# A change to a kernel

A Trainium2 kernel in raw Bass. Each change is traced through the code before it is run; then its result is given, and at the end why.

## The inputs

From the reference program:

~~~python
D_MODEL = 1024
BATCH = 1
SEQ = 256
DEPTH = 1
SB_HEADS = 8
SB_HEAD_DIM = 64
MLA_HEADS = 8
QK_NOPE_DIM = 64
QK_ROPE_DIM = 32
V_HEAD_DIM = 64
Q_LORA_RANK = 256
KV_LORA_RANK = 128
SB_WIDTH = SB_HEADS * SB_HEAD_DIM
MLA_WIDTH = MLA_HEADS * V_HEAD_DIM
D_MIX = SB_WIDTH + MLA_WIDTH
IN_COLS = 3 * SB_WIDTH + Q_LORA_RANK + KV_LORA_RANK + QK_ROPE_DIM
D_FF = 2816
CONV_WIDTH = 3
PLE_DIM = 256
Q_BLOCK = 128
ROPE_THETA = 10000.0
NORM_EPS = 1e-6
MAX_POS_OFFSET = 4096
CHUNK = 64
D_MIX_2 = D_MODEL
C_CONV = D_MIX_2 // 4
CONV_WIDTH_2 = 31
N_HEADS = 8
HEAD_DIM = 64
D_ATT = N_HEADS * HEAD_DIM
D_Q_LAT = 256
D_KV_LAT = 128
IDX_HEADS = 8
IDX_DIM = 64
TOPK_MAX = 256
C_POOL = D_MIX_2 // 4
POOL_WINDOWS = (2, 4, 8, 16)
POOL_GROUP = C_POOL // 4
N_GROUPS = 4
EXPERTS_PER_GROUP = 8
N_EXPERTS = N_GROUPS * EXPERTS_PER_GROUP
D_EXPERT = 512
MOE_BLOCK = 128
EPS = 1e-6
IN_SPLITS = (C_CONV, C_CONV, D_Q_LAT, D_KV_LAT, IDX_HEADS * IDX_DIM, IDX_DIM, IDX_HEADS, C_POOL)
def setup_inputs(seed=0):
    out = dict(first_inputs(seed))
    for name, value in second_inputs(seed + 1).items():
        if name != "x":
            out[name + "_2"] = value
    return out
def setup_inputs(seed=0):
    import zlib
    import numpy as np
    out = dict(_drawn_inputs(seed))
    spreads = {}
    factors = {'conv_b': 6.183,
     'g_ple_gate': 5.526,
     'b_ple_gate': 8.0,
     'norm1_g_2': 8.0,
     'conv_b_2': 52.749,
     'conv_ln_g_2': 8.0,
     'conv_ln_b_2': 50.986,
     'q_norm_g_2': 8.0,
     'kv_norm_g_2': 8.0,
     'w_uq_2': 3.159,
     'w_uk_2': 3.061,
     'pool_scale_2': 5.623,
     'norm2_g_2': 5.33,
     'router_g_b_2': 8.0,
     'router_e_b_2': 8.0}
    for name, (base, spread) in spreads.items():
        noise = np.random.default_rng([zlib.crc32(name.encode()), seed]).standard_normal(out[name].shape)
        drawn = base * np.exp(spread * noise) if base else spread * noise
        out[name] = __import__('jax').numpy.asarray(drawn.astype(out[name].dtype))
    for name, factor in factors.items():
        out[name] = (out[name] * factor).astype(out[name].dtype)
    return out
~~~

## The kernel

This version passes the check below. Parts that the changes do not touch are left out, as marked.

~~~python
import math
import itertools
import concourse.bass as bass
from concourse import mybir
from contextlib import ExitStack
import numpy as np
F32 = mybir.dt.float32
F32R = mybir.dt.float32r
I32 = mybir.dt.int32
ALU = mybir.AluOpType
ACT = mybir.ActivationFunctionType
AX = mybir.AxisListType
S = 256
# ... lines 14 to 59 left out
    def then_inc(self, signal, *key):
        signal.value += signal.step
        signal.at[key[0] if len(key) == 1 else key] = signal.value
        if self.ins is not None:
            self.ins.then_inc(signal.sem, signal.step)
        return (signal.sem, signal.value)
class Program:
# ... lines 67 to 69 left out
    def wait_ge(self, *marks):
        for mark in marks:
            if mark is None:
                continue
            sem, value = mark
            if value > self.passed.get(id(sem), 0):
                self.passed[id(sem)] = value
                if self.e is not None:
                    self.e.wait_ge(sem, value)
    def matmul(self, o, l, r, start, stop):
        return Issue(self.e and self.e.matmul(o, l, r, start=start, stop=stop, skip_group_check=True))
# ... lines 81 to 84 left out
    def copy(self, o, i, scale=1.0):
        return Issue(self.e and self.e.activation(o, i, ACT.Copy, scale=scale))
# ... lines 87 to 90 left out
    def tensor_tensor(self, o, a, b, op):
        return Issue(self.e and self.e.tensor_tensor(o, a, b, op))
# ... lines 93 to 106 left out
    def reduce(self, o, i, op):
        return Issue(self.e and self.e.tensor_reduce(o, i, AX.X, op))
# ... lines 109 to 113 left out
def build(nc, A, out):
    with ExitStack() as ctx:
# ... lines 116 to 129 left out
        yT = sb("yT", [128, 2048])
        with nc.sbuf_tensor("fr", [128, 17408], F32R) as fr:
            pass
        ar = sb("ar", [128, 17408])
# ... lines 134 to 138 left out
        misc = sb("misc", [128, 304])
        ps = ctx.enter_context(nc.psum_tensor("ps", [128, 8, 512], F32))
# ... lines 141 to 147 left out
        pe_mod, act_mod, dve_mod, pool_mod = signals("mod")
        pe_soft, act_soft, dve_soft, pool_soft = signals("soft")
# ... lines 150 to 154 left out
        pe_in2, act_in2, dve_in2, pool_in2 = signals("in2")
        pe_conv, act_conv, dve_conv, pool_conv = signals("conv")
        pe_out2, act_out2, dve_out2, pool_out2 = signals("out2")
# ... lines 158 to 171 left out
        def loaded(name, j, half=0):
            return ring_in[PLACE[name, j]][name, j, half]
        def col(name, k=0, n=1):
            o = COL[name][0] + k
            return cols[:, o:o + n]
# ... lines 177 to 179 left out
        def tile(buf, k, o=0):
            return buf[:, o + k * S:o + (k + 1) * S]
        def bank(b, lo=0, hi=512):
            return ps[:, b, lo:hi]
        def half(b, m):
            return ps[:, b, m * S:m * S + S]
        def wide(ap, n):
            return ap.rearrange("p (o t) -> p o t", o=1).broadcast_to([128, n, ap.shape[1]])
        def by(ap, n):
            return ap.rearrange("p (n t) -> p n t", t=n)
# ... lines 190 to 195 left out
        ident, ntri, ones = cn("ident"), cn("ntri"), cn("ones")
# ... lines 197 to 208 left out
        cmv = by(cm, 128)[:, 0:3:2, :]
        rcol, silu_c, mod, small = misc[:, 4:6], misc[:, 8:16], misc[:, 256:304], misc[:, 16:48]
# ... lines 211 to 230 left out
        partial, fac, mt, dg = misc[:, 56:60], misc[:, 72:78], yT, rb[:, 0, :]
# ... lines 232 to 234 left out
        def conv_place(j, part_):
            o = 1024 * (j % 2) + 512 * part_
            return yT[:, o:o + 512]
# ... lines 238 to 247 left out
        up, cacc, ctmp, qi, kiT, wiT = 0, 576, 1088, 1600, 2624, 2880
        cqn, ckvn, qu, qabs, vd, score = 3136, 3648, 3904, 4928, 6976, 8000
        rel, work, madd, p2, p4, p8, p16 = 8384, 9920, 10304, 10688, 11232, 11776, 12048
        pu, pmx, sA2, wT2, rwo, pwo = 12320, 12864, 13376, 14912, 16448, 16736
        UQ, UK, UV, RW = 0, 1024, 2048, 2560
        ut = misc[:, 128:256]
        upad = ar[:, up:up + 572].rearrange("p (c t) -> p c t", t=286)
        sig = ar[:, ctmp:ctmp + 512]
        acc = [ar[:, cacc + S * c:cacc + S * c + S] for c in range(2)]
        ki, wit, wi = ar[:, kiT:kiT + S], ar[64:72, wiT:wiT + S], misc[:, 80:96]
        sc, wk, ma = ar[:, score:score + 384], ar[:, work:work + 384], ar[:, madd:madd + 384]
        far = ar[0:64, score:score + 384].rearrange("p (c t) -> p c t", t=64)[:, 1:6:4, :]
        m8 = misc[:, 96:112]
        SPANS = ((0, 128, 0), (128, 384, 1))
        puv = ar[:, pu:pu + 544].rearrange("p (c t) -> p c t", t=272)
        mu, cvec = rb[:, 0, :], ar[:, cacc:cacc + 512]
        rw, pw = ar[:, rwo:rwo + 288], ar[:, pwo:pwo + 256]
        rw3 = rw.rearrange("p (k n) -> p k n", n=36)
# ... lines 266 to 272 stand in the diff
        sums = ar[:, 768:1024]
        TOKB = (2, 3, 4, 5)
        YB = (4, 5, 6, 7)
        def pview(o, c):
            return ar[:, o:o + 272 * c].rearrange("p (c t) -> p c t", t=272)
# ... lines 278 to 287 left out
        low, mxc = misc[:, 16:48], misc[:, 80:81]
        assert taken[0] <= 512
        rk = 1
        def bc(m, n):
            return m.broadcast_to([128, 2, n])
        def four(ap):
            return ap.rearrange("p j (g e) -> p j g e", e=8)
        def over_eight(ap):
            return ap.rearrange("p j (g o) -> p j g o", o=1).broadcast_to([128, 2, 4, 8])
        def fours(ap):
            return ap.rearrange("p (e o) -> p e o", o=1).broadcast_to([128, 4, 32])
# ... lines 299 to 309 left out
        part8, whole = misc[:, 16:32], misc[:, 32:38]
# ... lines 311 to 324 left out
        def expert_in(j):
            if j in more:
                return landed[f"again{j}" if j > 11 else f"more{j}"]["all"]
            return loaded("exps", j, int(j in (12, 13)))
# ... lines 329 to 334 left out
        def tensor(pe):
# ... lines 336 to 342 left out
            def turned_over(b, r):
                for j in range(2):
                    t = pe.matmul(bank(b, 128 * j, 128 * j + 128), r[:, j:j + 1].broadcast_to([128, 128]), ident, True, True)
                return t
# ... lines 347 to 437 left out
            for k in range(8):
# ... lines 439 to 452 left out
                if k == 3:
                    pe.wait_ge(act_lat["sq", 0])
                    for n in range(2):
                        t = pe.matmul(half(4, 0), ones, tile(sq, n), n == 0, n == 1)
                    t.then_inc(pe_lat, "norm", 0)
                    pe.wait_ge(act_lat["sq", 1])
                    pe.matmul(half(5, 0), ones, tile(sq, 0, 1024), True, True).then_inc(pe_lat, "norm", 1)
            stick_scores(2, act_stick["w", 0])
            stick_scores(3, act_stick["w", 1])
            for i in range(2):
                pe.wait_ge(pool_stick["w", i], act_lat["v", 1])
                weighted(i, pair(wT, i), vS, 6).then_inc(pe_stick, "values", i)
            for i in range(4):
                b = (4, 5, OB[1], OB[0])[i]
                pe.wait_ge(loaded("wqkv", 0), *((act_lat["root", 0], act_lat["root", 1]), (), (act_lat["v", 0],), (act_stick["o", 0],))[i])
# ... lines 468 to 485 left out
            for i in range(2, 4):
                pe.wait_ge(pool_stick["w", i], dve_lat["qm", 2])
                weighted(i, pair(wT, i), vS, 7).then_inc(pe_stick, "values", i)
# ... lines 489 to 491 left out
                    pe.matmul(ps[:, b + par, 0:128], ar[rows, q(par):q(par) + 128], ar[rows, k(par):k(par) + 128], True, True)
                    t = pe.matmul(ps[:, b + par, 128:384], ar[rows, q(par) + 128:q(par) + 256], ar[rows, k(par):k(par) + 256], True, True)
                t.then_inc(pe_soft, kind, "scores", i)
            def mla_scores(i):
                pe.wait_ge(act_lat["qm", 3], dve_lat["qm", 3], act_lat["km", 3], pool_lat["kr"],
# ... lines 497 to 503 stand in the diff
                pe.wait_ge(dve_soft[kind, "shares", i])
                for par in range(2):
                    for n, lo in ((0, 0), (1, 128), (2, 256)):
                        x = sbuf[:, par * 384 + lo:par * 384 + lo + 128]
                        t = pe.transpose(ps[:, b + par, n * 128:n * 128 + 128], x, ident)
                t.then_inc(pe_soft, kind, "turn", i)
            def values(kind, i, pbuf, v, *ready):
                pe.wait_ge(act_soft[kind, "turned", i], *ready)
                weighted(i, pbuf, v, OB[i // 2]).then_inc(pe_soft, kind, "values", i)
            mla_s, mla_p = (yT[:, 0:768], yT[:, 768:1536]), (ar[:, pA:pA + 768], sq[:, 1280:2048])
# ... lines 514 to 525 left out
            pe.matmul(half(7, 1), ones, sd[:, 0, :], True, True).then_inc(pe_wo, "total", 0)
            mla_scores(3)
            values("mla", 0, mla_p[0], vm, dve_lat["vm", 1], dve_lat["qm", 3])
            values("mla", 1, mla_p[1], vm)
# ... lines 530 to 533 left out
            values("mla", 2, mla_p[0], vm, act_wo["root", 0])
            mod_slot(6)
            values("mla", 3, mla_p[1], vm)
# ... lines 537 to 546 left out
            pe.wait_ge(act_soft["mla", "turned", 3])
            for n in range(2):
                for j in range(2):
                    out_products(j, n, range(4))
                    if (j, n) == (0, 0):
                        pe.wait_ge(dve_mod["mod", 0])
                        column_sums(5, [(tile(sq, k), act_wo["osq", k // 2]) for k in range(4)]).then_inc(pe_wo, "sums", 1)
                        pe.wait_ge(act_wo["sums", 1])
                        pe.matmul(half(5, 1), ones, sd[:, 1, :], True, True).then_inc(pe_wo, "total", 1)
# ... lines 556 to 616 left out
            def embed(j, n, *free):
                pe.wait_ge(loaded("wple", 0), landed["p"]["all"], *free)
# ... lines 619 to 652 left out
            turned_over(3, misc[:, 126:128]).then_inc(pe_joint, "ple", "over")
            mod_slot(11)
            pe.wait_ge(loaded("win2", 0), dve_gate["z", 0, 1], dve_gate["z", 1, 1])
            for k in range(8):
                pe.wait_ge(act_in2["h", k])
                for m in range(4):
                    t = pe.matmul(half(m // 2, m % 2), slot("win2", 0)[:, 512 * k + 128 * m:512 * k + 128 * m + 128], tile(hT, k),
                                  k == 0 and m % 2 == 0, k == 7)
            t.then_inc(pe_in2, "glu")
            mod_total(2, act_gate["e", 0, 1])
            def projected(o, j, step, lo, n=128):
                for k in range(8):
                    t = pe.matmul(o, slot("win2", j)[:, step * k + lo:step * k + lo + n], tile(hT, k), k == 0, k == 7)
                return t
            for j in range(2):
# ... lines 668 to 682 stand in the diff
                    t = pe.matmul(ps[:, b + par, 128:384], ar[rows, m + 128:m + 256], ki[rows, 0:256], True, True)
                t.then_inc(pe_in2, "scores", i)
            def column_root_sums(b, n, at):
                for j in range(2):
                    for k in range(n):
                        o = at + k * S + 128 * j
                        t = pe.matmul(ps[:, b, j:j + 1], sq[:, o:o + 128], ones[:, 0:1], j == 0 and k == 0, k == n - 1)
                return t
            for j in range(2):
                t = projected(half(4, j), 2, 512, 128 + 128 * j)
            t.then_inc(pe_conv, "cq")
            projected(half(6, 0), 2, 512, 384).then_inc(pe_conv, "ckv")
            for j in range(2):
                pe.wait_ge(loaded("win2", 3))
                t = projected(half(7, j), 3, 256, 128 * j)
                if j == 0:
                    pe.wait_ge(act_conv["sq", 0], act_in2["wi"])
                    column_root_sums(5, 2, 0).then_inc(pe_conv, "norm", 0)
                    pe.wait_ge(act_conv["sq", 1], act_in2["relu", 2])
                    column_root_sums(0, 1, 512).then_inc(pe_conv, "norm", 1)
            t.then_inc(pe_conv, "pool")
            pe.wait_ge(dve_conv["r", 0], act_conv["root", 0])
# ... lines 705 to 713 stand in the diff
                pe.wait_ge(loaded("wsm2", 0), act_conv["ckv"])
                for n in range(2):
                    for k in range(2):
                        pe.wait_ge(dve_conv["cq", k])
                        o = UQ + k * 512 + 256 * j + 128 * n
# ... lines 719 to 725 stand in the diff
                for par in range(2):
                    h = 2 * i + par
                    t = pe.matmul(half(b, par), slot("wsm2", 0)[:, UK + 128 * h:UK + 128 * h + 128], tile(ar, i, qu), True, True)
                    t.then_inc(pe_conv, "qa", i, par)
            for j in range(2):
                pe.wait_ge(act_conv["qa", j], dve_conv["ckv"])
# ... lines 732 to 738 stand in the diff
                              tile(yT, kk), b not in started, last)
                started.add(b)
                return t
            def mix_parts(i, ks):
                for n in range(2):
                    for k in ks:
                        mix_product(half(4 + i, n), 4 + i, i, k, n, False)
# ... lines 746 to 773 stand in the diff
            pe.wait_ge(loaded("wout2", 1))
            for kk in (0, 1, 6, 7, 2, 3):
                mix_product(bank(6, 0, S), 6, 2, kk, 0, False)
            def wout2_tile(k, ks):
                b, o = place[k]
                for kk in ks:
                    t = mix_product(bank(b, o, o + S), b, k // 2, kk, k % 2, kk == ks[-1])
                t.then_inc(pe_out2, "tile", k)
            def tile_logits(k):
                pe.wait_ge(dve_out2["x", k])
# ... lines 784 to 786 left out
                t.then_inc(pe_out2, "logits", k)
            pe.wait_ge(act_out2["at", 1])
            for k in range(4):
                wout2_tile(k, (4, 5))
            pe.wait_ge(pool_conv["rwg"])
# ... lines 792 to 812 left out
            pe.wait_ge(dve_out2["squares"])
            for j in range(2):
                t = pe.matmul(ps[:, ST, S + j:S + j + 1], sums[:, 128 * j:128 * j + 128], ones[:, 0:1], True, True)
# ... lines 816 to 820 left out
            pe.wait_ge(dve_route["M"], act_route["root"])
            pe.matmul(ps[:, rk, 0:64], ut, M.rearrange("p j n -> p (j n)"), True, False)
            pe.matmul(ps[:, rk, 32:64], ones, M[:, 0, :], False, True).then_inc(pe_route, "rank")
            def gather(g, n):
                b = 2 + n
                pe.wait_ge(dve_exp["chosen", g, 1], dve_exp["y", g - 1 if n or g == 1 else g - 2, n], act_exp["row", 1, 0] if g == 4 and n == 0 else None)
                for c in range(4):
                    k = 4 * n + c
                    for j in range(2):
                        t = pe.matmul(ps[:, b, 128 * c:128 * c + 128], yT[:, 1024 * j + 128 * k:1024 * j + 128 * k + 128],
# ... lines 831 to 934 left out
        def scalar(act):
            def row_root(o, i, dim):
                return act.activation(o, i, ACT.Sqrt, bias=eps, scale=1.0 / dim)
# ... lines 938 to 1033 left out
            def turned(kind, i, p):
# ... lines 1035 to 1146 left out
            for i, (f, n) in enumerate(DOWN_ORDER):
# ... lines 1148 to 1151 left out
                if (f, n) == (8, 1):
                    act.activation(misc[:, 2:3], eps, ACT.Sqrt).then_inc(act_down, "tables")
# ... lines 1154 to 1163 left out
            def gate_rounded(n, k):
                src, hi, _ = gate_part(n, k)
                act.wait_ge(loaded("wgate", n), pe_gate[1, 0, k] if n else pe_down[21, 1, 1])
                act.copy(hi, src).then_inc(act_gate, "hi", n, k)
            def gate_input(k):
                act.wait_ge(dve_joint["ffn", "x", k])
                act.copy(tile(fr, k, GX[0]), tile(xT, k), col("g_ple_gate", k)).then_inc(act_gate, "x_hi", k)
# ... lines 1171 to 1190 left out
            for n in range(2):
                for j in range(2):
# ... lines 1193 to 1196 left out
                    if n and j:
                        act.activation(misc[:, 2:3], eps, ACT.Sqrt).then_inc(act_gate, "tables")
# ... lines 1199 to 1204 left out
            for k in range(8):
                act.wait_ge(dve_in2["h", k])
                act.activation(tile(hT, k), tile(hT, k), ACT.Identity, bias=mod[:, k:k + 1]).then_inc(act_in2, "h", k)
            act.wait_ge(pe_in2["glu"])
            act.activation(sig, bank(1), ACT.Sigmoid).then_inc(act_in2, "gate")
# ... lines 1210 to 1219 stand in the diff
                act.wait_ge(pe_in2["scores", i], dve_in2["weighed", i - 2] if i > 1 else None)
                act.activation(as2(ar[:, rel + 768 * (i % 2):rel + 768 * (i % 2) + 768]), two(2 * (i % 2)), ACT.Relu).then_inc(act_in2, "relu", i)
            act.wait_ge(pe_conv["cq"])
            t = act.copy(yT[:, 0:512], bank(4)).then_inc(act_conv, "cq")
            act.wait_ge(t)
            act.activation(sq[:, 0:512], yT[:, 0:512], ACT.Square).then_inc(act_conv, "sq", 0)
            act.wait_ge(pe_conv["ckv"])
            t = act.copy(yT[:, 512:768], half(6, 0)).then_inc(act_conv, "ckv")
            act.wait_ge(t)
            act.activation(sq[:, 512:768], yT[:, 512:768], ACT.Square).then_inc(act_conv, "sq", 1)
            for i, (b, dim, c) in enumerate(((5, 256, 116), (0, 128, 120))):
                act.wait_ge(pe_conv["norm", i])
                row_root(misc[:, c:c + 2], ps[:, b, 0:2], dim).then_inc(act_conv, "root", i)
# ... lines 1233 to 1246 stand in the diff
            for j in range(2):
                act.wait_ge(pe_conv["vd", j])
                act.copy(ar[:, vd + 512 * j:vd + 512 * j + 512], bank((7, 5)[j])).then_inc(act_conv, "vd", j)
            act.wait_ge(dve_conv["dn"], dve_conv["cq", 1])
            for c in range(2):
                act.activation(tile(yT, c), acc[c], ACT.Silu, scale=col("ln_g", c), bias=col("ln_b", c)).then_inc(act_conv, "mix", c)
            dsa_s, dsa_p = ([pair(o, i) for i in range(2)] for o in (sA2, wT2))
            def dsa_out(p):
                act.wait_ge(pe_soft["dsa", "values", 2 * p + 1], dve_conv["ckv"])
                act.copy(yT[:, 512 + 512 * p:1024 + 512 * p], bank(OB[p])).then_inc(act_out2, "at", p)
# ... lines 1257 to 1263 stand in the diff
            shares("dsa", 2, dsa_s[0], 0.125)
            dsa_out(0)
            shares("dsa", 3, dsa_s[1], 0.125)
            turned("dsa", 2, dsa_p[0])
            turned("dsa", 3, dsa_p[1])
            dsa_out(1)
            act.tables("sqrt_and_others")
            for k in range(8):
                act.wait_ge(dve_out2["x", k], pool_out2["squares", k - 4] if k > 4 else None)
                act.activation(tile(sq, k % 4) if k else sums, tile(xT, k), ACT.Square).then_inc(act_out2, "xsq", k)
            act.wait_ge(pe_route["cols"])
            row_root(misc[:, 112:114], ps[:, ST, S:S + 2], 1024).then_inc(act_route, "root")
            act.wait_ge(dve_route["rh"], pe_out2["logits", 7])
            for n in (0, 2, 1, 3):
                act.wait_ge(pe_route["tokens", n])
                act.copy(yT[:, 512 * n:512 * n + 512], bank(TOKB[n]), misc[:, 114 + n // 2:115 + n // 2]).then_inc(act_route, "h", n)
# ... lines 1280 to 1283 left out
            def modulated(g, k, x):
                o = sq[:, 1024 * (g % 2) + 128 * k:1024 * (g % 2) + 128 * k + 128]
                act.activation(o, x, ACT.Identity, scale=gc[:, k:k + 1], bias=sh[:, k:k + 1]).then_inc(act_exp, "x", g, k)
# ... lines 1287 to 1294 left out
            act.wait_ge(dve_conv["gc"])
# ... lines 1296 to 1310 left out
            for i in range(5):
                lo, n = (256 * i, 256) if i < 3 else (768 + 128 * (i - 3), 128)
                for j in range(2):
                    act.wait_ge(pe_end["sum", j, i])
# ... lines 1315 to 1317 left out
            row_root(whole[:, 2:4], whole[:, 0:2], 1024).then_inc(act_end, "root")
# ... lines 1319 to 1322 left out
        def vector(dve):
# ... lines 1324 to 1452 left out
                dve.tensor_copy(ar[:, modp:modp + 512], bank(4 if s else 5)).then_inc(dve_mod, "sum", s)
            def mod_total(s):
                turned = ps[:, 5, 0:16].rearrange("p (c q) -> p q c", q=4)
                o, mb = (x.rearrange("p (q c) -> p q c", c=4) for x in (mod[:, 16 * s:16 * s + 16], col("mod_b", 16 * s, 16)))
                dve.wait_ge(pe_mod["total", s])
                dve.tensor_tensor(o, turned, mb, ALU.add).then_inc(dve_mod, "mod", s)
# ... lines 1459 to 1606 left out
            dve.wait_ge(pool_conv["ut"])
            dve.scalar_tensor_tensor(ut, ident, -1000.0, ut, ALU.mult, ALU.add).then_inc(dve_conv, "ut")
            t = dve.scalar_tensor_tensor(gc1, mod[:, 8:16], 1.0, col("norm1_g", 0, 8), ALU.add, ALU.mult).then_inc(dve_in2, "gain")
            dve.wait_ge(t, pe_joint["ple", "over"])
            for k in range(8):
                dve.scalar_tensor_tensor(tile(hT, k), tile(xT, k), gc1[:, k:k + 1], half(3, 0), ALU.mult, ALU.mult).then_inc(dve_in2, "h", k)
            mod_sum(2)
            mod_total(2)
            dve.wait_ge(act_in2["gate"], pool_conv["pad"])
            t = dve.tensor_tensor(upad[:, :, 30:286], by(bank(0), S), by(sig, S), ALU.mult).then_inc(dve_in2, "glu")
            dve.wait_ge(t)
            for c in range(2):
                dve.tensor_scalar(acc[c], upad[:, c, 0:S], col("conv_k2", 31 * c), col("conv_b2", c), ALU.mult, ALU.add).then_inc(
                    dve_conv, "tap", 0, c)
            for k in range(1, 31):
                for c in range(2):
                    dve.wait_ge(dve_conv["tap", k - 1, c])
                    dve.scalar_tensor_tensor(acc[c], upad[:, c, k:k + S], col("conv_k2", 31 * c + k), acc[c], ALU.mult, ALU.add).then_inc(
                        dve_conv, "tap", k, c)
            t = [None, None]
            for i in range(4):
                dve.wait_ge(act_in2["relu", i], act_in2["wi"])
                for par in range(2):
                    h = 2 * i + par
                    dve.wait_ge(t[1])
                    for lo, hi, c in SPANS:
# ... lines 1633 to 1635 left out
                        if h == 0:
                            t[c] = dve.tensor_scalar(o, x, w8, 0.0, ALU.mult, ALU.add).then_inc(dve_in2, "weighed", i)
                        else:
                            t[c] = dve.scalar_tensor_tensor(o, x, w8, o, ALU.mult, ALU.add).then_inc(dve_in2, "weighed", i)
            dve.wait_ge(t[1])
            t = dve.memset(far, OUTSIDE).then_inc(dve_in2, "far")
            dve.wait_ge(t)
            t = dve.tensor_copy(wk, sc).then_inc(dve_in2, "work")
            tw = [t, t]
            def top_rounds(n):
                for _ in range(n):
                    for lo, hi, c in SPANS:
                        dve.wait_ge(tw[c])
                        tw[c] = dve.max(m8[:, 8 * c:8 * c + 8], wk[:, lo:hi]).then_inc(dve_in2, "top")
                    for lo, hi, c in SPANS:
                        dve.wait_ge(tw[c])
                        tw[c] = dve.match_replace(wk[:, lo:hi], m8[:, 8 * c:8 * c + 8], wk[:, lo:hi], GONE).then_inc(dve_in2, "top")
            top_rounds(4)
            for i, c in enumerate((116, 120)):
                dve.wait_ge(act_conv["root", i])
                dve.reciprocal(misc[:, c + 2:c + 4], misc[:, c:c + 2]).then_inc(dve_conv, "r", i)
            top_rounds(3)
            dve.wait_ge(pe_conv["over", 0], act_conv["cq"])
            for k in range(2):
                dve.scalar_tensor_tensor(tile(ar, k, cqn), tile(yT, k), col("q_norm", k), half(5, 0), ALU.mult, ALU.mult).then_inc(dve_conv, "cq", k)
            dve.wait_ge(pe_conv["over", 1], act_conv["ckv"])
            dve.scalar_tensor_tensor(ar[:, ckvn:ckvn + S], yT[:, 512:768], col("kv_norm"), half(0, 0), ALU.mult, ALU.mult).then_inc(dve_conv, "ckv")
# ... lines 1663 to 1683 stand in the diff
                shares("dsa", i, dsa_s[i % 2])
            for k in range(8):
                b, o = place[k]
                dve.wait_ge(pe_out2["tile", k | 1 if k < 4 else k])
                dve.scalar_tensor_tensor(tile(xT, k), bank(b, o, o + S), mod[:, 16 + k:17 + k], tile(xT, k), ALU.mult, ALU.add).then_inc(dve_out2, "x", k)
            dve.wait_ge(pool_out2["squares", 6], act_out2["xsq", 7])
            dve.tensor_tensor(sums, sums, tile(sq, 3), ALU.add).then_inc(dve_out2, "squares")
            dve.wait_ge(act_route["root"])
            r_h = misc[:, 114:116]
            dve.reciprocal(r_h, misc[:, 112:114]).then_inc(dve_route, "rh")
            dve.wait_ge(pe_out2["logits", 7], dve_route["rh"], pool_conv["pm"], pool_conv["rwg"])
            for j in range(2):
                t = dve.scalar_tensor_tensor(lg[:, j, :], ps[:, LG, 36 * j:36 * j + 36], r_h[:, j:j + 1], rbias, ALU.mult, ALU.add).then_inc(
                    dve_route, "lg", j)
            dve.wait_ge(t)
            t = dve.reduce(gm[:, :, 0], lg[:, :, 0:4], ALU.max).then_inc(dve_route, "gm")
            dve.wait_ge(t)
            t = dve.tensor_tensor(goh, lg[:, :, 0:4], bc(gm, 4), ALU.is_equal).then_inc(dve_route, "gis")
            rv = cn("rev")[:, 0:4].rearrange("p (o n) -> p o n", o=1).broadcast_to([128, 2, 4])
# ... lines 1703 to 1705 left out
            t = dve.reduce(gm2[:, :, 0], goh, ALU.max).then_inc(dve_route, "gm2")
            dve.wait_ge(t)
            t = dve.tensor_tensor(goh, goh, bc(gm2, 4), ALU.is_equal).then_inc(dve_route, "goh")
            dve.tensor_tensor(gdiff, lg[:, :, 0:4], bc(gm, 4), ALU.subtract).then_inc(dve_route, "gdiff")
            dve.memset(few, 3.0e38).then_inc(dve_route, "few")
            dve.wait_ge(t)
            t = dve.tensor_scalar(away, goh, BIG, BIG, ALU.mult, ALU.subtract).then_inc(dve_route, "away")
# ... lines 1713 to 1725 left out
            def choose(g):
                dve.wait_ge(*((pe_exp["gather", g - 2, 7], pool_exp["weighed", g - 2, 1]) if g > 1 else ()),
                            dve_route["key"] if g else None)
                for j in range(2):
                    k, nth = (key[:, j, 4 * g:4 * g + 4], cn("iota")) if g else (ps[:, rk, 32 * j:32 * j + 4], low)
                    nb = nth.rearrange("p (o c) -> p o c", o=1).broadcast_to([128, 4, 32])
                    dve.tensor_tensor(choice_part(S_, g, j), fours(k), nb, ALU.is_equal).then_inc(dve_exp, "chosen", g, j)
            def modulated(g, k, x):
                o = sq[:, 1024 * (g % 2) + 128 * k:1024 * (g % 2) + 128 * k + 128]
                dve.tensor_scalar(o, x, gc[:, k:k + 1], sh[:, k:k + 1], ALU.mult, ALU.add).then_inc(dve_exp, "x", g, k)
# ... lines 1736 to 1756 left out
            t = dve.tensor_tensor(denom, denom, gs, ALU.mult).then_inc(dve_route, "both")
# ... lines 1758 to 1802 left out
        def gpsimd(pool):
# ... lines 1804 to 1806 left out
            def spread_cond(i, t, *free):
# ... lines 1808 to 1811 left out
                return pool.tensor_copy(by(c, 32)[:, :, 0], silu_c).then_inc(pool_mod, "cond", i)
# ... lines 1813 to 1822 left out
            t = pool.tensor_copy(ar[R, km:km + 2048].rearrange("p (h t) -> p h t", t=S),
                                 ar[R, rt:rt + S].rearrange("p (o t) -> p o t", o=1).broadcast_to([32, 8, S])).then_inc(pool_lat, "kr")
# ... lines 1825 to 1830 left out
            def rest(signal, key, src, hi, lo, t, ready):
                pool.wait_ge(t, ready)
                return pool.tensor_tensor(lo, src, hi.bitcast(F32), ALU.subtract).then_inc(signal, *key)
# ... lines 1834 to 1855 left out
                for k in ks:
                    t = rest(pool_gate, ("lo", n, k), *gate_part(n, k), t, act_gate["hi", n, k])
            pool.wait_ge(t, dve_joint["ple", "x", 7])
            t = pool.memset(ar[:, up:up + 576], 0.0).then_inc(pool_conv, "pad")
            pool.wait_ge(t)
# ... lines 1861 to 1873 stand in the diff
            t = pool.tensor_tensor(pview(p4, 2)[:, :, 16:272], pview(p2, 2)[:, :, 16:272], pview(p2, 2)[:, :, 14:270],
                                   ALU.add).then_inc(pool_conv, "p4")
            q4, q8 = pview(p4, 2)[:, 1:2, :], pview(p8, 1)
            pool.wait_ge(t)
            t = pool.tensor_tensor(q8[:, :, 16:272], q4[:, :, 16:272], q4[:, :, 12:268], ALU.add).then_inc(pool_conv, "p8")
            pool.wait_ge(t)
            t = pool.tensor_tensor(pview(p16, 1)[:, :, 16:272], q8[:, :, 16:272], q8[:, :, 8:264], ALU.add).then_inc(pool_conv, "p16")
            for lo, src, c in ((0, p2, 0), (64, p4, 0), (0, p8, 1), (64, p16, 1)):
                o = CON["rcount"][0] + S * c
                pool.wait_ge(t, landed["rcount"]["all"])
                t = pool.tensor_tensor(ar[lo:lo + 64, pmx + S * c:pmx + S * c + S], ar[lo:lo + 64, src + 16:src + 272],
                                       con[lo:lo + 64, o:o + S], ALU.mult).then_inc(pool_conv, "mean", c)
# ... lines 1886 to 1894 stand in the diff
            for k in range(1, 7):
                pool.wait_ge(t, act_out2["xsq", k], act_out2["xsq", 0])
                t = pool.tensor_tensor(sums, sums, tile(sq, k % 4), ALU.add).then_inc(pool_out2, "squares", k)
            for g in range(GROUPS):
                for j in range(2):
# ... lines 1900 to 1902 left out
        def used(name, j, half=1):
# ... lines 1904 to 1911 left out
            return {
# ... lines 1913 to 1915 left out
                ("wgate", 1): (dve_gate["lo", 1, 6], pool_gate["lo", 1, 7]), ("win2", 0): (pe_in2["glu"],), ("win2", 1): (pe_in2["qi", 1],),
                ("win2", 2): (pe_conv["ckv"],), ("win2", 3): (pe_conv["pool"],), ("wsm2", 0): (pe_conv["vd", 1], pool_conv["rw"]),
                ("wout2", 0): (pe_out2["tile", 3],), ("wout2", 1): (pe_out2["tile", 7],)}[name, j]
        def sync(sp):
# ... lines 1920 to 1926 left out
            def ring_load(name, j):
                n = {("win", 3): 3584, ("wqkv", 0): 3072, ("wdown", 5): 2048, ("wple", 0): 2048, ("win2", 3): 2048,
# ... lines 1929 to 2117 left out
        for main, over in engines:
# ... lines 2119 to 2162 left out
def lay_out(I):
# ... lines 2164 to 2195 left out
        for half in range(2):
# ... lines 2197 to 2223 left out
    ki = w[:, 1408:1472]
# ... lines 2225 to 2262 left out
~~~

## The check

Each version is built for the chip and then run in the instruction-level simulator with its race detector on. The run must end, and the outputs must be finite and agree with the reference within bounds. A version can fail by a data race, a semaphore race, a deadlock, NaN or inf, wrong values, a read of memory that it has not written, or a refusal by the build. The simulator fills memory that was never written with NaN and refuses most reads of bytes that still belong to an earlier tile.

## Change 1, to the kernel above

~~~diff
--- before.py
+++ after.py
@@ -266,7 +266,7 @@
         gc, gc1, sh = misc[:, 48:56], misc[:, 64:72], mod[:, 24:32]
         rwg = ar[:, ctmp:ctmp + 288]
         rbias = col("router_b", 0, 36)
-        rwsh, rsum = ar[:, p2:p2 + 288], ar[:, p4:p4 + 36]
+        rwsh, rsum = ar[:, pwo + 256:pwo + 544], ar[:, pwo + 544:pwo + 580]
         LG, ST = 0, 1
         place = {k: (4 + k // 2, S * (k % 2)) for k in range(4)}
         place.update({4: (6, 0), 5: (2, 0), 6: (7, 0), 7: (3, 0)})
@@ -497,7 +497,7 @@
                            act_soft["mla", "turned", i - 2] if i > 1 else act_stick["w", 2 + i])
                 scores("mla", i, lambda par: qm + S * (2 * i + par), 0, lambda par: km + S * (2 * i + par), 0, slice(0, 96))
             def dsa_scores(i):
-                pe.wait_ge(act_conv["qa", i], dve_conv["ckv"], act_soft["dsa", "turned", i - 2] if i > 1 else dve_conv["dn"])
+                pe.wait_ge(act_conv["qa", i], dve_conv["ckv"], act_soft["dsa", "turned", i - 2] if i > 1 else dve_conv["dn"] if i else None)
                 scores("dsa", i, lambda par: qabs + S * (2 * i + par), 0, lambda par: ckvn, 0, slice(0, 128))
             def turn(kind, i, sbuf):
                 b = 2 * (i % 2)
@@ -668,15 +668,16 @@
                 pe.wait_ge(loaded("win2", 1), (act_joint["ple", "rroot"], dve_in2["h", 7])[j])
                 projected(half(2 + j, 0), 1, 512, 256 * j)
                 projected(half(2 + j, 1), 1, 512, 256 * j + 128).then_inc(pe_in2, "qi", j)
-            pe.wait_ge(loaded("win2", 2), dve_mod["sum", 2])
-            projected(ps[0:72, 4, 0:S], 2, 512, 0, 72).then_inc(pe_in2, "ki")
+                if j == 0:
+                    pe.wait_ge(loaded("win2", 2), dve_mod["sum", 2])
+                    projected(ps[0:72, 4, 0:S], 2, 512, 0, 72).then_inc(pe_in2, "ki")
             pe.wait_ge(act_in2["wit"], dve_mod["mod", 2])
             for j in range(2):
                 t = pe.matmul(ps[:, 5, 8 * j:8 * j + 8], wit[:, 128 * j:128 * j + 128], ident[64:72, 64:72], True, True)
             t.then_inc(pe_in2, "wi")
             for i in range(4):
                 b = 2 * (i % 2)
-                pe.wait_ge(act_in2["ki"], act_in2["qi", 1], act_in2["relu", i - 2] if i > 1 else None, dve_in2["glu"])
+                pe.wait_ge(act_in2["ki"], act_in2["qi", i // 2], act_in2["relu", i - 2] if i > 1 else None, dve_in2["glu"])
                 for par in range(2):
                     rows, m = slice(64 * par, 64 * par + 64), qi + S * i
                     pe.matmul(ps[:, b + par, 0:128], ar[rows, m:m + 128], ki[rows, 0:128], True, True)
@@ -705,9 +706,9 @@
             turned_over(5, misc[:, 118:120]).then_inc(pe_conv, "over", 0)
             pe.wait_ge(dve_conv["r", 1], act_conv["root", 1])
             turned_over(0, misc[:, 122:124]).then_inc(pe_conv, "over", 1)
-            pe.wait_ge(dve_conv["tap", 30, 1], act_in2["relu", 2])
+            pe.wait_ge(dve_conv["tap", 30, 1], act_in2["relu", 3])
             for k in range(2):
-                t = pe.matmul(half(1, 0), ones, tile(ar, k, cacc), k == 0, k == 1)
+                t = pe.matmul(half(3, 0), ones, tile(ar, k, cacc), k == 0, k == 1)
             t.then_inc(pe_conv, "mu")
             for j in range(2):
                 b = 4 if j == 0 else 6
@@ -719,7 +720,7 @@
                         t = pe.matmul(half(b, n), slot("wsm2", 0)[:, o:o + 128], tile(ar, k, cqn), k == 0, k == 1)
                 t.then_inc(pe_conv, "qu", j)
             pe.wait_ge(act_conv["dsq"], act_conv["mu"])
-            column_root_sums(1, 2, 768).then_inc(pe_conv, "norm", 2)
+            column_root_sums(3, 2, 768).then_inc(pe_conv, "norm", 2)
             for i in range(4):
                 b = (7, 5, 4, 6)[i]
                 pe.wait_ge(act_conv["qu", i // 2], (act_conv["pool"], dve_conv["cq", 1], None, None)[i])
@@ -732,7 +733,9 @@
                 pe.matmul(bank((7, 5)[j]), ar[:, ckvn + 128 * j:ckvn + 128 * j + 128], slot("wsm2", 0)[:, UV:UV + 512],
                           True, True).then_inc(pe_conv, "vd", j)
             pe.wait_ge(dve_conv["r", 2], act_conv["root", 2])
-            turned_over(1, misc[:, 126:128]).then_inc(pe_conv, "over", 2)
+            turned_over(3, misc[:, 126:128]).then_inc(pe_conv, "over", 2)
+            pe.wait_ge(dve_out2["rsum"], act_conv["qa", 3])
+            pe.matmul(ps[:, 6, 0:36], ones, rsum, True, True).then_inc(pe_out2, "rbias")
             started = set()
             def mix_product(o, b, i, kk, n, last):
                 t = pe.matmul(o, slot("wout2", i // 2)[:, kk * 512 + 256 * (i % 2) + 128 * n:kk * 512 + 256 * (i % 2) + 128 * n + 128],
@@ -746,28 +749,27 @@
             dsa_s, dsa_p = ([pair(o, i) for i in range(2)] for o in (sA2, wT2))
             dsa_scores(0)
             dsa_scores(1)
-            pe.wait_ge(pool_conv["rw"], act_conv["vd", 1], pool_conv["pm"])
+            pe.wait_ge(pool_conv["rw"], act_conv["vd", 0], pool_conv["pm"])
             for c in range(2):
-                t = pe.matmul(half(5, c), pw[:, 128 * c:128 * c + 128], tile(ar, c, pmx), True, True)
+                t = pe.matmul(half(7, c), pw[:, 128 * c:128 * c + 128], tile(ar, c, pmx), True, True)
                 t.then_inc(pe_out2, "pool", c)
             pe.wait_ge(loaded("wout2", 0), act_conv["mix", 1], act_conv["qa", 2])
             mix_parts(0, (0, 1))
+            pe.wait_ge(act_conv["vd", 1])
+            mix_parts(1, (0, 1))
             turn("dsa", 0, dsa_s[0])
-            pe.wait_ge(act_out2["pool", 1])
-            mix_parts(1, (0, 1))
-            pe.wait_ge(dve_out2["rsum"], act_conv["vd", 0])
-            pe.matmul(ps[:, 7, 0:36], ones, rsum, True, True).then_inc(pe_out2, "rbias")
             dsa_scores(2)
             turn("dsa", 1, dsa_s[1])
-            values("dsa", 0, dsa_p[0], vd, act_conv["vd", 1], act_conv["qa", 3])
+            values("dsa", 0, dsa_p[0], vd, act_conv["vd", 1], dve_out2["rbias"])
             dsa_scores(3)
+            pe.wait_ge(act_out2["pool", 1])
             mix_parts(0, (6, 7))
             values("dsa", 1, dsa_p[1], vd)
             mix_parts(1, (6, 7))
             turn("dsa", 2, dsa_s[0])
             pe.wait_ge(act_out2["at", 0])
             mix_parts(0, (2, 3))
-            values("dsa", 2, dsa_p[0], vd, dve_out2["rbias"])
+            values("dsa", 2, dsa_p[0], vd, act_out2["pool", 1])
             turn("dsa", 3, dsa_s[1])
             mix_parts(1, (2, 3))
             values("dsa", 3, dsa_p[1], vd)
@@ -1210,10 +1212,11 @@
             for j in range(2):
                 act.wait_ge(pe_in2["qi", j])
                 act.copy(ar[:, qi + 512 * j:qi + 512 * j + 512], bank(2 + j)).then_inc(act_in2, "qi", j)
-            act.wait_ge(pe_in2["ki"])
-            act.copy(ki[0:64, :], ps[0:64, 4, 0:S]).then_inc(act_in2, "ki_top")
-            act.copy(wit, ps[64:72, 4, 0:S], 512 ** -0.5).then_inc(act_in2, "wit")
-            act.copy(ki[64:128, :], ps[0:64, 4, 0:S]).then_inc(act_in2, "ki")
+                if j == 0:
+                    act.wait_ge(pe_in2["ki"])
+                    act.copy(ki[0:64, :], ps[0:64, 4, 0:S]).then_inc(act_in2, "ki_top")
+                    act.copy(wit, ps[64:72, 4, 0:S], 512 ** -0.5).then_inc(act_in2, "wit")
+                    act.copy(ki[64:128, :], ps[0:64, 4, 0:S]).then_inc(act_in2, "ki")
             act.wait_ge(pe_in2["wi"])
             act.copy(wi, ps[:, 5, 0:16]).then_inc(act_in2, "wi")
             for i in range(4):
@@ -1233,14 +1236,14 @@
             act.wait_ge(pe_conv["pool"], pool_conv["zero"])
             act.copy(puv[:, :, 16:272], by(bank(7), S)).then_inc(act_conv, "pool")
             act.wait_ge(pe_conv["mu"])
-            act.copy(mu, half(1, 0), 1.0 / 256).then_inc(act_conv, "mu")
+            act.copy(mu, half(3, 0), 1.0 / 256).then_inc(act_conv, "mu")
             act.wait_ge(pool_conv["d"])
             act.activation(sq[:, 768:1280], cvec, ACT.Square).then_inc(act_conv, "dsq")
             for j in range(2):
                 act.wait_ge(pe_conv["qu", j])
                 act.copy(ar[:, qu + 512 * j:qu + 512 * j + 512], bank(4 + 2 * j)).then_inc(act_conv, "qu", j)
             act.wait_ge(pe_conv["norm", 2])
-            row_root(misc[:, 124:126], ps[:, 1, 0:2], 256).then_inc(act_conv, "root", 2)
+            row_root(misc[:, 124:126], ps[:, 3, 0:2], 256).then_inc(act_conv, "root", 2)
             for i in range(4):
                 act.wait_ge(pe_conv["qa", i, 1])
                 act.copy(ar[:, qabs + 512 * i:qabs + 512 * i + 512], bank((7, 5, 4, 6)[i])).then_inc(act_conv, "qa", i)
@@ -1257,7 +1260,7 @@
             shares("dsa", 0, dsa_s[0], 0.125)
             act.wait_ge(pe_out2["pool", 1])
             for c in range(2):
-                act.copy(tile(yT, 6 + c), half(5, c), col("pool_scale", c)).then_inc(act_out2, "pool", c)
+                act.copy(tile(yT, 6 + c), half(7, c), col("pool_scale", c)).then_inc(act_out2, "pool", c)
             shares("dsa", 1, dsa_s[1], 0.125)
             turned("dsa", 0, dsa_p[0])
             turned("dsa", 1, dsa_p[1])
@@ -1663,21 +1666,21 @@
             top_rounds(1)
             dve.wait_ge(tw[1])
             dve.tensor_scalar(ma, wk, -3.3e38, -BIG, ALU.is_ge, ALU.mult).then_inc(dve_in2, "mask")
+            dve.wait_ge(pool_conv["rwsh"])
+            dve.reduce(rsum, rwsh.rearrange("p (k n) -> p n k", n=36), ALU.add).then_inc(dve_out2, "rsum")
             dve.wait_ge(act_conv["root", 2])
             dve.reciprocal(misc[:, 126:128], misc[:, 124:126]).then_inc(dve_conv, "r", 2)
             dve.wait_ge(pe_conv["over", 2], pool_conv["d"])
-            dve.tensor_tensor(by(cvec, S), by(cvec, S), wide(half(1, 0), 2), ALU.mult).then_inc(dve_conv, "dn")
+            dve.tensor_tensor(by(cvec, S), by(cvec, S), wide(half(3, 0), 2), ALU.mult).then_inc(dve_conv, "dn")
             dve.scalar_tensor_tensor(gc, mod[:, 32:40], 1.0, col("norm2_g", 0, 8), ALU.add, ALU.mult).then_inc(dve_conv, "gc")
+            dve.wait_ge(pe_out2["rbias"])
+            dve.tensor_tensor(rbias, ps[:, 6, 0:36], col("router_b", 0, 36), ALU.add).then_inc(dve_out2, "rbias")
             dsa_s, dsa_mask = [pair(sA2, i) for i in range(2)], ma.rearrange("p (o n) -> p o n", o=1).broadcast_to([128, 2, 384])
             dve.wait_ge(dve_in2["mask"])
             for i in range(2):
                 maxima("dsa", i, dsa_s[i], dsa_mask, 0.125)
-            dve.wait_ge(pool_conv["rwsh"])
-            dve.reduce(rsum, rwsh.rearrange("p (k n) -> p n k", n=36), ALU.add).then_inc(dve_out2, "rsum")
             for i in range(2):
                 shares("dsa", i, dsa_s[i])
-            dve.wait_ge(pe_out2["rbias"])
-            dve.tensor_tensor(rbias, ps[:, 7, 0:36], col("router_b", 0, 36), ALU.add).then_inc(dve_out2, "rbias")
             for i in range(2, 4):
                 maxima("dsa", i, dsa_s[i % 2], dsa_mask, 0.125)
             for i in range(2, 4):
@@ -1861,13 +1864,16 @@
             t = pool.memset(ar[:, p2:pu + 544], 0.0).then_inc(pool_conv, "zero")
             pool.wait_ge(t)
             t = pool.tensor_tensor(ut, ones, ntri, ALU.add).then_inc(pool_conv, "ut")
-            pool.wait_ge(t, act_conv["mu"])
-            t = pool.tensor_tensor(by(cvec, S), by(cvec, S), wide(mu, 2), ALU.subtract).then_inc(pool_conv, "d")
             w = slot("wsm2", 0)
             pool.wait_ge(t, loaded("wsm2", 0))
             t = pool.tensor_copy(rw, w[:, RW:RW + 288]).then_inc(pool_conv, "rw_copy")
             pool.wait_ge(t)
             t = pool.tensor_copy(pw, w[:, RW + 288:RW + 544]).then_inc(pool_conv, "rw")
+            pool.wait_ge(t, dve_mod["mod", 2])
+            t = pool.tensor_tensor(rwsh.rearrange("p (k n) -> p k n", n=36), rw3,
+                                   sh.rearrange("p (k o) -> p k o", o=1).broadcast_to([128, 8, 36]), ALU.mult).then_inc(pool_conv, "rwsh")
+            pool.wait_ge(t, act_conv["mu"])
+            t = pool.tensor_tensor(by(cvec, S), by(cvec, S), wide(mu, 2), ALU.subtract).then_inc(pool_conv, "d")
             pool.wait_ge(t, act_conv["pool"])
             t = pool.tensor_tensor(pview(p2, 2)[:, :, 16:272], puv[:, :, 16:272], puv[:, :, 15:271], ALU.add).then_inc(pool_conv, "p2")
             pool.wait_ge(t)
@@ -1886,9 +1892,6 @@
             pmv = by(ar[:, pmx:pmx + 512], S)
             pool.wait_ge(t)
             t = pool.tensor_tensor(pmv, pmv, puv[:, :, 16:272], ALU.subtract).then_inc(pool_conv, "pm")
-            pool.wait_ge(t, dve_mod["mod", 2])
-            t = pool.tensor_tensor(rwsh.rearrange("p (k n) -> p k n", n=36), rw3,
-                                   sh.rearrange("p (k o) -> p k o", o=1).broadcast_to([128, 8, 36]), ALU.mult).then_inc(pool_conv, "rwsh")
             pool.wait_ge(t, dve_conv["gc"], dve_in2["glu"])
             t = pool.tensor_tensor(rwg.rearrange("p (k n) -> p k n", n=36), rw3,
                                    gc.rearrange("p (k o) -> p k o", o=1).broadcast_to([128, 8, 36]), ALU.mult).then_inc(pool_conv, "rwg")
~~~

### Trace

1. The hunks, in order.
- Names: `rwsh` and `rsum` leave `p2`/`p4` for `ar` columns from `pwo + 256`.
- `dsa_scores`: the `dve_conv["dn"]` wait is kept only for i = 1.
- PE in2: the `ki` projection (bank 4) moves between qi 0 and qi 1. The score wait changes from `act_in2["qi", 1]` to `act_in2["qi", i // 2]`.
- PE conv: mu, norm 2 and over 2 move from bank 1 to bank 3, and the wait becomes relu 3.
- PE: the `rbias` matmul moves to bank 6, right after over 2.
- PE mixer: pool products move from bank 5 to bank 7, and waits are reshuffled.
- ACT: the `ki` copies move between the two qi copies. Mu and root 2 read bank 3, and pool reads bank 7.
- DVE: `rsum` and `rbias` move earlier, and `dn` reads bank 3.
- Pool: `rw_copy`, `rw` and `rwsh` come before `d`.

2. Space for the new names. `pwo` = 16736, so `rwsh` is 16992..17280 and `rsum` is 17280..17316. `ar` has 17408 columns, so both are in bounds. `pw` ends at 16992, so neither touches it. Pool writes `rwsh` before `pool_conv["rwsh"]`, which DVE awaits before the reduce. The PE matmul awaits `dve_out2["rsum"]`. Pool's `sh` is `mod[:, 24:32]`, written by the s = 1 total, which is earlier on DVE than the awaited `dve_mod["mod", 2]`. Earlier users of these columns through `modp` or `fr` have offsets in lines left out, so nothing is concluded about them. The same holds for the earlier writes of `rw` and `pw`.

3. Can the moved `ki` projection hang? PE waits for `loaded("win2", 2)` and `dve_mod["sum", 2]` before qi 1. DVE reaches `mod_sum(2)` after its eight `h` instructions, which do not depend on qi. ACT does qi 0, then waits for `pe_in2["ki"]`, which PE issues without needing ACT's qi. No cycle appears on the printed lines. The ring placement is left out.

4. Counts on `act_in2` after the move. h 0..7 are 1..8 (if nothing hidden uses it), gate 9, qi 0 = 10, ki_top 11, wit 12, ki 13, qi 1 = 14, wi 15, relu 0 = 16. Before the change qi 1 came ahead of ki_top, so any wait on `ki` also covered qi 1. Now it does not.

5. The score loop by hand.
- i = 0: b = 0, banks 0 and 1. The waits are `ki` (13), `qi 0` (10) and `dve_in2["glu"]`. Bank 0 was read by the DVE glu product. Bank 1 was read by ACT's `gate`, which glu awaits. The operands are `ar` columns qi..qi+256, written by the qi 0 copy. Closed.
- i = 1: b = 2 * (1 % 2) = 2, banks 2 and 3. The waits are `ki` (13), `act_in2["qi", 1 // 2]` = qi 0 (10), None for relu, and glu. The operand columns qi+256..qi+512 come from qi 0, so the data is ready. The output for par = 1 is `ps[:, 3, 0:128]` and `ps[:, 3, 128:384]`.
- ACT's j = 1 copy is `act.copy(ar[:, qi + 512 * j:...], bank(2 + j))`, which reads all of bank 3 at increment 14.
- i = 2: qi 1 and relu 0 are awaited, banks 0 and 1. i = 3: relu 1, banks 2 and 3. Both are ordered.

6. Does another wait order ACT's qi 1 read of bank 3 before PE's i = 1 write? The PE waits between `pe_in2["qi", 1]` and that write are `act_in2["wit"]` (12), `dve_mod["mod", 2]`, and the score waits.
- wit is earlier than qi 1 on ACT.
- `mod 2` follows `pe_mod["total", 2]` and DVE's own work. The printed `mod_total` has no ACT wait on qi.
- glu awaits `act_in2["gate"]` (9) and the pool pad.
- `act_in2["wi"]` (15) is awaited only by later instructions.

None reaches 14. PE's own completion of qi 1 only lets ACT start the copy. The read by ACT and the write by PE on bank 3, same partitions and columns 0..384, are therefore unordered. The Trainium skill's page on PSUM says that two engines on one bank × quadrant at the same time raise `PSUM_COLLISION` and that reads return wrong data. It asks for a semaphore guard by bank.

7. Would timing hide it? After qi 1, PE still does wi and the four score matmuls of i = 0, so ACT's copy may often finish first. That is a schedule, not an order, and the wait that ordered them is gone.

8. Bank 3 later. The mu matmul waits for relu 3, so the score reads of bank 3 are done. Norm 2 waits for `act_conv["mu"]`, the only reader of mu's bank. Over 2 waits for root 2. The DVE `dn` read follows over 2, and `dsa_scores(1)` on banks 2 and 3 waits for `dn`. `dsa_scores(0)` on banks 0 and 1 needs bank 0's over 1 to be read, covered by `dve_conv["ckv"]`. Bank 1 was last used by scores i = 2, covered by the relu 3 wait. These close.

9. Banks 4 to 7. The `rbias` product in bank 6 waits for qa 3, the last reader of bank 6. `values("dsa", 0)` waits for the `rbias` read. Pool products in bank 7 wait for vd 0, which ACT read from bank 7. `mix_parts(1)` in bank 5 waits for vd 1, and `values` for i = 2 waits for `act_out2["pool", 1]`. The definition of `OB` is left out, but the waits cover both banks 6 and 7.

10. Deadlock among the moved blocks. DVE waits for `rwsh`, which needs the wsm2 load and mod 2. PE's `rbias` matmul comes after over 2 and needs `rsum`, which DVE issues before `r 2`. DVE awaits `pe_out2["rbias"]` after `dn`. PE reaches it once ACT has made qa 3, which needs no later DVE step. Pool's `d` now waits for wsm2, which ACT's `dsq` then inherits. No printed line makes that load wait for `d`.

11. Weighing. The moves into banks 3, 6 and 7 are guarded. The score wait for i = 1 lost its cover of the qi 1 read of bank 3, because `ki` now precedes qi 1 on ACT. The missing order is there on every schedule, and it is met early in the second mixer. The forecast is a data race on PSUM bank 3 between PE scores i = 1 and ACT's qi 1 copy.

Verdict before the run: it fails with a data race (chance of passing: 8 in 100).

### Result

The version failed with a data race.

~~~text
PsumBankConflict: PSUM bank conflict (core 0): Activation READ(ps) and the earlier PE WRITE(ps) both use PSUM bank 3, partitions 0-31, and nothing orders them: the earlier instruction is PE instruction #2227 and engine Activation is only synchronized with PE instructions through #2217.
Prior Instruction I-3792 :  PE Matmult out=[dt.float32@ps_set+1664:[[4096, 128], [1, 256]]] in=[dt.float32@ar_set+1116736:[[17408, 64], [1, 256]], dt.float32@ar_set+1116096:[[17408, 64], [1, 128]]] start_tensor_calc=True stop_tensor_calc=True tile_size=(64, 128) tile_position=(64, 0)  update:S[pe_in2]++1
Current Instruction I-11936 : ACT Activation wait:S[pe_in2]>=4 out=[dt.float32@ar_set+2112:[[17408, 128], [1, 512]]] in=[dt.float32@ps_set+1536:[[4096, 128], [1, 512]], 0, 1, 0] func=ActivationFunctionType.Copy  update:S[act_in2]++1
~~~

## Trying a fix

Step 6 found this. The PE write at `ps` offset 1664 is scores i = 1, par = 1, in bank 3; the Activation read at 1536, waiting `pe_in2` >= 4, is the qi 1 copy. `act_in2["qi", i // 2]` is the fault. Scores 1 must await qi 1; scores 0 need not.

~~~diff
--- before.py
+++ after.py
@@ -678,5 +678,5 @@
             for i in range(4):
                 b = 2 * (i % 2)
-                pe.wait_ge(act_in2["ki"], act_in2["qi", i // 2], act_in2["relu", i - 2] if i > 1 else None, dve_in2["glu"])
+                pe.wait_ge(act_in2["ki"], act_in2["qi", min(i, 1)], act_in2["relu", i - 2] if i > 1 else None, dve_in2["glu"])
                 for par in range(2):
                     rows, m = slice(64 * par, 64 * par + 64), qi + S * i
~~~

Scores 1 now await the copy that reads bank 3, while scores 0 still start after qi 0, `ki` and glu. No cycle arises: ACT's qi 1 copy needs only PE's qi 1 projection, issued earlier. No count changes. The remaining risk is a hidden second race: Pool now writes `rw`, `pw` and `rwsh` before its wait for `act_conv["mu"]`, and earlier users of those columns are left out. A pass remains more likely. Chance of passing: 77 in 100.

The patched version passed the check.

The pass confirms that awaiting qi 1 before scores 1 ends the bank 3 race, and that the hidden second race the forecast feared does not show in the simulator; the patched version was not run on a chip. It cures the fault. Scores 1 give up only the start before the qi 1 copy that caused the race; scores 0 keep their earlier wait. The moved hunks passed together, none was tested alone.

## Why change 1 failed

A matmul must be ordered after the earlier uses, by other engines, of the bank and quadrants it writes, as well as after the writes of its operands. In the passing kernel the waits on `act_in2["wit"]` and `act_in2["ki"]` name instructions that follow both qi copies on ACT, so they covered the qi 1 read as well; `wait_ge` then emits nothing for `act_in2["qi", 1]`, whose count is lower. After the change the ki copies precede qi 1 on ACT, and `i // 2` asks only for qi 0 at scores 1. The race took both edits.

The PSUM page of the Trainium skill says different engines in one bank and quadrant at once collide, and colliding readers mostly get wrong data. On a chip the qi 1 copy could take wrong values if the two overlap or PE overwrites bank 3 first; the failing version was not run on one.

The trace in hindsight. The forecast was right. Steps 5 and 6 decided it and hold. Step 7's "gone" is loose: the waits on `wit` and `ki`, which ordered the two before, are still there but no longer cover qi 1, as step 4 says of `ki`. The patched version differs from the failing one only in this wait, so its pass also settles for the simulator the doubts about ring placement (step 3), earlier users of the new columns (step 2) and the value of `OB` (step 9). Those steps rested on left-out lines, as did the place of the s = 1 total in step 2 and the source of `pe_mod["total", 2]` in step 6.

To carry over. When a matmul's wait is relaxed to the copy that fills its operands, also check which instruction of another engine still uses the PSUM bank and quadrants it writes, and whether another wait used to cover that instruction only by its place in the engine's order.
